# A change to a kernel

A Trainium2 kernel in Tile. Each change is traced through the code before it is run; then its result is given, and at the end why.

## The inputs

From the reference program:

~~~python
D_MODEL = 1024
BATCH = 1
SEQ = 1024
DEPTH = 2
PLE_DIM = 256
N_EVEN = (DEPTH + 1) // 2
N_ODD = DEPTH // 2
A_WIDTH = D_MODEL // 2
A_GROUPS = 4
A_GROUP_DIM = A_WIDTH // A_GROUPS
A_CHUNK = 128
B_HEADS = 4
B_HEAD_DIM = (D_MODEL // 2) // B_HEADS
B_WIDTH = B_HEADS * B_HEAD_DIM
B_CONV = 4
B_CHUNK = 64
C_HEADS = 8
C_HEAD_DIM = D_MODEL // (2 * C_HEADS)
C_VALUE_DIM = 2 * C_HEAD_DIM
Q_BLOCK = 128
D_FF = 4 * D_MODEL
EVEN_IN = 2 * A_WIDTH + 4 * B_WIDTH + 2 * B_HEADS
NORM_EPS = 1e-6
RES_SCALE = 0.5
kernel_name = 'hybrid_gmlp_gdn_diffattn_trunk'
_drawn_inputs = setup_inputs
def setup_inputs(seed: int = 0) -> dict:
    key = jax.random.key(seed)
    ks = jax.random.split(key, 32)
    f32 = jnp.float32
    def normal(k, shape, scale):
        return jax.random.normal(k, shape, f32) * scale
    def gain(k, shape):
        return 1.0 + 0.1 * jax.random.normal(k, shape, f32)
    dt = jnp.exp(jax.random.uniform(ks[9], (N_EVEN, B_HEADS), f32,
                                    minval=math.log(1e-3), maxval=math.log(1e-1)))
    return {
        'x': normal(ks[0], (BATCH, SEQ, D_MODEL), 1.0),
        'p': normal(ks[1], (DEPTH, BATCH, SEQ, PLE_DIM), 1.0),
        'ln_mix_e': gain(ks[2], (N_EVEN, D_MODEL)),
        'w_in_e': normal(ks[3], (N_EVEN, D_MODEL, EVEN_IN), D_MODEL ** -0.5),
        'gmlp_v_gain': gain(ks[4], (N_EVEN, A_WIDTH)),
        'gmlp_ws': normal(ks[5], (N_EVEN, A_GROUPS, A_CHUNK, A_CHUNK), A_CHUNK ** -0.5),
        'gmlp_bs': gain(ks[6], (N_EVEN, A_GROUPS, A_CHUNK)),
        'gdn_conv': normal(ks[7], (N_EVEN, B_CONV, 3 * B_WIDTH), B_CONV ** -0.5),
        'gdn_a_log': jnp.log(jax.random.uniform(ks[8], (N_EVEN, B_HEADS), f32, minval=1.0, maxval=16.0)),
        'gdn_dt_bias': dt + jnp.log(-jnp.expm1(-dt)),
        'gdn_out_gain': gain(ks[10], (N_EVEN, B_HEAD_DIM)),
        'w_out_e': normal(ks[11], (N_EVEN, A_WIDTH + B_WIDTH, D_MODEL), (A_WIDTH + B_WIDTH) ** -0.5 * RES_SCALE),
        'ln_mix_o': gain(ks[12], (N_ODD, D_MODEL)),
        'w_qkv_o': normal(ks[13], (N_ODD, D_MODEL, 3 * C_HEADS * C_VALUE_DIM), D_MODEL ** -0.5),
        'attn_q_gain': gain(ks[14], (N_ODD, C_HEAD_DIM)),
        'attn_k_gain': gain(ks[15], (N_ODD, C_HEAD_DIM)),
        'diff_lambda': normal(ks[16], (N_ODD, 4, C_HEAD_DIM), 0.1),
        'attn_sub_gain': gain(ks[17], (N_ODD, C_VALUE_DIM)),
        'w_out_o': normal(ks[18], (N_ODD, C_HEADS * C_VALUE_DIM, D_MODEL), (C_HEADS * C_VALUE_DIM) ** -0.5 * RES_SCALE),
        'ln_mlp': gain(ks[19], (DEPTH, D_MODEL)),
        'w_mlp1': normal(ks[20], (DEPTH, D_MODEL, D_FF), D_MODEL ** -0.5),
        'w_mlp2': normal(ks[21], (DEPTH, D_FF, D_MODEL), D_FF ** -0.5 * RES_SCALE),
        'ln_ple': gain(ks[22], (DEPTH, D_MODEL)),
        'w_ple_gate': normal(ks[23], (DEPTH, D_MODEL, D_MODEL), D_MODEL ** -0.5),
        'w_ple_proj': normal(ks[24], (DEPTH, PLE_DIM, D_MODEL), PLE_DIM ** -0.5 * RES_SCALE),
    }
def setup_inputs(seed=0):
    import zlib
    import numpy as np
    out = dict(_drawn_inputs(seed))
    spreads = {}
    factors = {'gmlp_v_gain': 3.496,
     'attn_q_gain': 3.067,
     'attn_k_gain': 3.262,
     'ln_ple': 5.002,
     'diff_lambda': 3.143}
    for name, (base, spread) in spreads.items():
        noise = np.random.default_rng([zlib.crc32(name.encode()), seed]).standard_normal(out[name].shape)
        drawn = base * np.exp(spread * noise) if base else spread * noise
        out[name] = __import__('jax').numpy.asarray(drawn.astype(out[name].dtype))
    for name, factor in factors.items():
        out[name] = (out[name] * factor).astype(out[name].dtype)
    return out
~~~

## The kernel

This version passes the check below. Parts that the changes do not touch are left out, as marked.

~~~python
import contextlib
import functools
import itertools
import math
from contextlib import ExitStack
import concourse.bass as bass
import concourse.tile as tile
from concourse import mybir
from concourse.masks import make_identity
F32 = mybir.dt.float32
F32R = mybir.dt.float32r
AF = mybir.ActivationFunctionType
# ... lines 13 to 38 left out
SYSTEMS = "k0 k1,k2 k3 d0,d1 s0,d2 s1 k4,d3 s2 k5,s3 k6 k7,d4 d5,d6 s4,d7 s5,s6,s7,,,,".split(",")
# ... lines 40 to 42 left out
class Ordered:
# ... lines 44 to 48 left out
        self.lag, self.last, self.before = lag, None, [None] * lag
# ... lines 50 to 52 left out
    def behind(self, inst, mark):
        self.tc.add_manual_dep(inst.ins, mark, mybir.DependencyInfo(mybir.DependencyClass.NoSync, mybir.DependencyReason.DATA), reason="order of issue")
    def _next(self, inst):
        self.mark = inst.ins.name
# ... lines 57 to 72 left out
        self.tiles = []
# ... lines 74 to 81 left out
        raw = self.T.raw(ks.stop - ks.start, self.m)
# ... lines 83 to 85 left out
    def at(self, k, cols=slice(None)):
# ... lines 87 to 103 left out
class Trunk:
    def __init__(self, tc, ctx):
# ... lines 106 to 109 left out
        self.hp = ctx.enter_context(tc.tile_pool(name="hs", bufs=1))
        ctx.enter_context(tc.tile_pool(name="gap", bufs=1)).tile([P, 8], F32, name="gap")
        self.tp = ctx.enter_context(tc.tile_pool(name="tmp", bufs=TB))
        self.sp = ctx.enter_context(tc.tile_pool(name="small", bufs=2))
        self.rp = ctx.enter_context(tc.tile_pool(name="region", bufs=1))
# ... lines 115 to 135 left out
    def slot(self, tag, shape, dt=F32, name="s"):
# ... lines 137 to 145 left out
        return self.wp.tile([P, n, m], F32, tag="raw", name=self.nm("raw"), bufs=RB)
    def parts(self, raw, lo_engine):
        hi, lo = (self.wp.tile(list(raw.shape), F32R, tag="w", name=self.nm("w"), bufs=WB) for _ in range(2))
        self.split(raw, hi, lo, lo_engine)
        self.low_mark = self.split_mark
# ... lines 151 to 241 left out
    def split(self, src, hi, lo, lo_engine=None):
        inst = self.nc.scalar.copy(hi, src)
        mark = self.casts.pop(0) if self.casts else None
        if mark:
            self.pe.behind(inst, mark)
# ... lines 247 to 250 left out
        self.split_mark = inst.ins.name
# ... lines 252 to 296 left out
    def mlp(self, x, x_tags, gain, w1, w2, gain_next, h_dram, p, last, side=iter(()), gates=iter(())):
# ... lines 298 to 307 left out
        def operands():
# ... lines 309 to 318 left out
            t1s = []
            def make_t4():
# ... lines 321 to 323 left out
                t1s.extend(tt(self.tmp(), x22[k], x11[k], ALU.subtract) for k in range(4))
                return t4
            def make_t1():
                b22.extend(self.split(x22[k], *self.hs_parts(1, 4 + k)) for k in range(4))
                return [self.split(t1s[k], *t) for k, t in enumerate(large((x_tags[0][1], x_tags[1][1])))]
# ... lines 329 to 340 left out
        def product(raws, b, ps=None):
# ... lines 342 to 344 left out
            for i in range(2):
                for k in range(4):
                    self.mm3(ps[i], [y[:, k % 2, i * P : (i + 1) * P] for y in a[k // 2]], b[k], new and k == 0, k == 3, not new)
                marks.append(self.pe.mark)
# ... lines 349 to 383 left out
        def fourth(c, s2):
            a12 = block(c, 0, 1)
            for i in range(2):
                tt(a12[i], a12[i], s2[i], ALU.subtract)
# ... lines 388 to 411 left out
        def rest(c):
            u, g11 = us.pop(c), g11s.pop(c)
            g12, g21, g22, v, g2 = work()
            s1, s2, s3, a22 = sums(c)
# ... lines 416 to 418 left out
            ps6 = product(s2, t2)
# ... lines 420 to 427 left out
            if not t1:
                t1.extend(make_t1())
            ps = product(s1, t1)
            plus(g22, v, ps)
            save(2, c, g22)
            product(fourth(c, s2), b22, ps)
# ... lines 434 to 444 left out
        def chained(c):
            u, g11, x = us.pop(c), g11s.pop(c), xs.pop(c)
            g12, g21, g22, v, g2 = work()
            s1, s2, s3, a22 = sums(c)
            product(s2, t2, x)
            for i in range(2):
                nc.scalar.copy(u[i], x[i])
            y = product(s1, t1)
# ... lines 453 to 466 left out
            product(fourth(c, s2), b22, y)
# ... lines 468 to 479 left out
        t4, t1, b22 = [], [], []
# ... lines 481 to 509 left out
        def left(n, kt):
# ... lines 511 to 520 left out
            if n == 3:
                s4 = load2(raw(), 0, 1, kt)
                tt(s4, s4, keep[0, kt], ALU.add)
                return tt(s4, s4, keep[1, kt], ALU.subtract)
# ... lines 525 to 528 left out
        def product2(n, ps, new=False, beside={}):
            for kt in range(NK):
# ... lines 531 to 545 left out
                marks.append(self.pe.mark)
        def add(m0, h, ps, done=lambda m, h: None):
# ... lines 548 to 569 left out
        if last:
# ... lines 571 to 574 left out
            self.mlp_mark = self.pe.mark
            add(0, 1, x, square)
        else:
            product2(2, y, True)
            add(0, 1, y, square)
            both = self.slot("B", [P, 2, HT], F32, "t1")
            t1 = [both[:, 0], both[:, 1], self.slot("d0", [P, HT], F32, "t1"), self.sp.tile([P, HT], F32, tag="rb1", name=self.nm("t1"), bufs=1)]
            def make_t1(k):
                nc.scalar.activation(t1[k], acc[k][0], AF.Copy, scale=gain_next[:, k : k + 1])
                nc.vector.scalar_tensor_tensor(t1[k], acc[k][1], gain_next[:, k : k + 1], t1[k], ALU.mult, ALU.subtract)
                self.hs_new[1][k] = self.split(t1[k], *self.hs_parts(1, k))
# ... lines 586 to 588 left out
            self.mlp_mark = self.pe.mark
            add(4, 1, x, put)
            self.t1 = t1
# ... lines 592 to 610 left out
        raw = self.tmp().rearrange("p (k m) -> p k m", k=2)
# ... lines 612 to 617 left out
    def ple(self, pT, acc, wpj, gain, gain_next, h_dram):
        nc = self.nc
        R = range(4)
        t1 = self.t1
        rings = itertools.cycle((("w", WB), ("raw", RB), ("w", WB), ("raw", RB), ("w", WB)))
        hs, rb, sqs = list(self.hs), list(self.rb), self.sqs[1]
        b11, b21, t1s, b22 = hs[0][0:4], hs[0][4:], hs[1][0:4], hs[1][4:]
# ... lines 625 to 637 left out
        def scaled(out, m, h, b, op):
            nc.vector.scalar_tensor_tensor(out, acc[m][h], gain[:, m : m + 1], b, ALU.mult, op)
            return out
        def right(half, k0, make):
            return [self.split(make(k), *self.hs_parts(half, k0 + k)) for k in R]
# ... lines 643 to 673 left out
        t2s = right(0, 0, lambda k: scaled(t1[k], 4 + k, 1, t1[k], ALU.subtract))
# ... lines 675 to 678 left out
        for q in R:
            nc.scalar.copy(w[q], product(q, a[5], t1s, bank(), True))
        a[7] = load(7)
        def make_t3(k):
            z = self.tmp()
            nc.scalar.activation(z, acc[k][1], AF.Copy, scale=gain[:, k : k + 1])
            return scaled(z, 4 + k, 1, z, ALU.subtract)
        t3s = right(0, 4, make_t3)
        t4s = right(1, 0, lambda k: scaled(t1[k], 4 + k, 0, t1[k], ALU.subtract))
# ... lines 688 to 712 left out
                put(m, 1)
        self.hs[1] = self.hs_new[1]
    def values(self, acc, gain, w_qkv):
        nc = self.nc
        r = self.r
        R = range(4)
        a11, a12, a22 = self.hs[0][0:4], self.hs[0][4:], self.hs[1][4:]
        v_dram = self.dp.tile([NT, P, D], F32, name="v_dram")
        def tt(a, b, op=ALU.add, out=None):
            out = a if out is None else out
            nc.vector.tensor_tensor(out, a, b, op)
            return out
        def raw(j, l, k):
            t = self.raw(1, HT)
            c0 = 2 * D + l * HT
            nc.sync.dma_start(t[:, 0], w_qkv[(4 * j + k) * P : (4 * j + k + 1) * P, c0 : c0 + HT])
            return t[:, 0]
        def ring():
            return self.wp.tile([P, 1, HT], F32R, tag="w", name=self.nm("w"), bufs=WB)[:, 0]
        def right(make):
            return [self.split(make(k), ring(), ring()) for k in R]
        def place(tag):
            if tag[0] == "A":
                t = self.slot(tag, [P, 4, HT], F32R, "s")
                return [t[:, k] for k in R]
            return [self.slot(f"c{k}", [P, HT], F32R, "s") for k in R]
        def left(tags, ts):
            his, los = (place(t) for t in tags)
            return [self.split(ts[k], his[k], los[k]) for k in R]
        def scaled(out, m, h, b, op, mark=None):
            inst = nc.vector.scalar_tensor_tensor(out, acc[m][h], gain[:, m : m + 1], b, ALU.mult, op)
            if mark:
                self.pe.behind(inst, mark)
            return out
        def banks():
            return [self.mm_ps() for _ in R]
        def product(ps, a, b, new=False):
            for k in R:
                for q in R:
                    self.mm3(ps[q], [y[:, q * P : (q + 1) * P] for y in a[k]], b[k], new and k == 0, k == 3, not new)
        def copies(tiles, ps, h):
            for q in R:
                nc.scalar.activation(tiles[q], ps[q], AF.Copy, scale=r[h][:, q : q + 1])
        def store(i, l, q, t):
            nc.sync.dma_start(v_dram[4 * i + q, :, l * HT : (l + 1) * HT], t)
        def close(i, l, ps, plus):
            for q in R:
                t = self.tmp()
                nc.vector.scalar_tensor_tensor(t, ps[q], r[i][:, q : q + 1], plus[q], ALU.mult, ALU.add)
                store(i, l, q, t)
        b21 = right(lambda k: raw(1, 0, k))
        t1 = [self.slot(f"c{8 + k}", [P, HT], F32, "t1") for k in R]
        t2 = [self.slot(f"c{4 + k}", [P, HT], F32, "t2") for k in R]
        for k in R:
            tt(raw(0, 1, k), raw(0, 0, k), ALU.subtract, t1[k])
        x, y = banks(), banks()
        u = [self.slot(t, [P, HT], F32, "u") for t in ("c12", "c13", "d0")]
        u.append(self.sp.tile([P, HT], F32, tag="rb0", name=self.nm("u"), bufs=1))
        product(y, a12, b21, True)
        copies(u, y, 0)
        b11 = right(lambda k: raw(0, 0, k))
        for k in R:
            inst = nc.vector.tensor_tensor(t2[k], t1[k], raw(1, 1, k), ALU.subtract)
            self.pe.behind(inst, self.ple_mark)
        product(x, a11, b11, True)
        close(0, 0, x, u)
        self.pe.floor = self.pe.mark
        r[1] = self.rms(1, self.sqs[1], rows=False, pt=y[0])[0]
        self.pe.floor = None
        t4s = right(lambda k: tt(raw(1, 0, k), t2[k]))
        for k in R:
            nc.scalar.activation(acc[k][1], acc[k][1], AF.Copy, scale=gain[:, k : k + 1])
            scaled(acc[4 + k][1], 4 + k, 1, acc[k][1], ALU.add, self.split_mark)
        s1, s3, s4 = ([acc[m + k][h] for k in R] for m, h in ((4, 1), (0, 1), (4, 0)))
        product(y, a22, t4s, True)
        s2 = [scaled(self.slot(f"c{k}", [P, HT], F32, "s2"), k, 0, s1[k], ALU.subtract) for k in R]
        s2s = left(("A4", "A5"), s2)
        t2s = right(lambda k: t2[k])
        mark = self.split_mark
        w = [self.sp.tile([P, HT], F32, tag=n, name=self.nm("w"), bufs=1) for n in ("rb1", "sqs0", "sqs1")]
# ... lines 793 to 805 stand in the diff
        def make_t3(k):
            b = raw(1, 1, k)
            self.pe.behind(nc.vector.tensor_tensor(b, b, raw(0, 1, k), ALU.subtract), mark)
            return b
        s3s = left(("A4", "A5"), s3)
        t3s = right(make_t3)
        product(x, s3s, t3s)
        close(1, 1, x, t)
        close(1, 0, x, w)
        s4s = left(("A3", "A2"), s4)
        b22 = right(lambda k: raw(1, 1, k))
        product(y, s4s, b22)
        close(0, 1, y, u)
        return v_dram
    def ple_out(self, pT, acc, gain, wg, wpj, out):
        nc = self.nc
        o = out.rearrange("(t p) f -> p t f", p=P)
        rh = self.sp.tile([P, NT], F32, tag="rh", name=self.nm("rh"))
        nc.vector.tensor_scalar(rh[:, 0:4], self.r[0], 0.5, None, ALU.mult)
        a11, a12, a22 = self.hs[0][0:4], self.hs[0][4:], self.hs[1][4:]
        R = range(4)
        def tt(out, a, b, op):
            nc.vector.tensor_tensor(out, a, b, op)
            return out
        def scaled(out, m, h, b, op):
            nc.vector.scalar_tensor_tensor(out, acc[m][h], gain[:, m : m + 1], b, ALU.mult, op)
            return out
        def raw(j, l, k):
            t = self.raw(1, HT)
            nc.sync.dma_start(t[:, 0], wg[(4 * j + k) * P : (4 * j + k + 1) * P, l * HT : (l + 1) * HT])
            return t[:, 0]
        def right(n, make):
            b = []
            for k in R:
                src = make(k)
                if n % 2:
                    hi, lo = (self.slot(f"c{2 * k + i}", [P, HT], F32R, "w") for i in range(2))
                else:
                    hi, lo = (self.wp.tile([P, 1, HT], F32R, tag="w", name=self.nm("w"), bufs=WB)[:, 0] for _ in range(2))
                b.append(self.split(src, hi, lo))
            return b
        def left(half, k0, make):
            return [self.split(make(k), *self.hs_parts(half, k0 + k)) for k in R]
        def weight_p(l):
            ws = []
            for k in range(2):
                t = self.raw(1, HT)
                nc.sync.dma_start(t[:, 0], wpj[k * P : (k + 1) * P, l * HT : (l + 1) * HT])
                if k:
                    hi, lo = (self.slot(f"c{12 + i}", [P, HT], F32R, "wp") for i in range(2))
                else:
                    both = self.slot("B", [P, 2, HT], F32R, "wp")
                    hi, lo = both[:, 0], both[:, 1]
                ws.append(self.split(t[:, 0], hi, lo))
            return ws
        def product(q, a, b, ps=None):
            new = ps is None
            ps = self.mm_ps() if new else ps
            for k in R:
                self.mm3(ps, [y[:, q * P : (q + 1) * P] for y in a[k]], b[k], new and k == 0, k == 3, not new)
            return ps
        def projected(i, q, wp, cols=slice(0, HT)):
            pp = self.aux_ps()
            for k in range(2):
                self.mm3(pp[:, cols], [x[:, q * P : (q + 1) * P] for x in pT[i][k]], [x[:, cols] for x in wp[k]], k == 0, k == 1)
            return pp
        def transposed(i, l, q):
            pt = self.aux([P, HT], "tr", "tr")
            for m in R:
                self.pe.transpose(pt[:, m * P : (m + 1) * P], acc[4 * l + m][i][:, q * P : (q + 1) * P], self.ident)
            return pt
        def others(i, l, q, wp):
            return projected(i, q, wp), transposed(i, l, q)
        def gate(i, q, ps, plus, cols=slice(0, HT)):
            y = self.tmp()
            if plus is not None:
                tt(y[:, cols], plus[:, cols], ps[:, cols], ALU.add)
                ps = y
            nc.scalar.activation(y[:, cols], ps[:, cols], AF.Tanh, scale=rh[:, 4 * i + q : 4 * i + q + 1])
            return y
# ... lines 886 to 891 left out
        b11 = right(0, lambda k: raw(0, 0, k))
        b21 = right(1, lambda k: raw(1, 0, k))
# ... lines 894 to 911 left out
        t4s = right(2, make_t4)
# ... lines 913 to 915 left out
        s1, s2 = ([self.hp.tile([P, HT], F32, tag=f"{n}1{k}", name=self.nm("s")) for k in R] for n in ("hi", "lo"))
        for k in R:
            z = self.tmp()
            nc.scalar.activation(z, acc[k][1], AF.Copy, scale=gain[:, k : k + 1])
            scaled(s1[k], 4 + k, 1, z, ALU.add)
            scaled(s2[k], k, 0, s1[k], ALU.subtract)
        s2s = left(0, 0, lambda k: s2[k])
        t2s = right(3, lambda k: t2[k])
# ... lines 924 to 931 left out
        def make_s3(k):
            z = self.tmp()
            nc.scalar.activation(z, acc[k][1], AF.Copy, scale=gain[:, k : k + 1])
            return scaled(z, k, 0, z, ALU.subtract)
        t3s = right(4, make_t3)
# ... lines 937 to 945 left out
        t1s = right(5, make_t1)
# ... lines 947 to 950 left out
        s4s = left(0, 4, lambda k: scaled(s2[k], 4 + k, 0, s2[k], ALU.add))
        b22 = right(6, lambda k: raw(1, 1, k))
        wp = weight_p(1)
        pss = []
        for q in R:
            pss.append(product(q, s1s, t1s))
# ... lines 957 to 963 left out
        self.pe.floor = self.pe.mark
# ... lines 965 to 971 left out
    def load_x(self, rows, half, gain, h_dram, first_gain=None):
# ... lines 973 to 991 left out
        if not half:
            early = [bank(0), bank(1)]
            for ts, n in ((range(2), WAIT[0]), (range(2, 4), WAIT[1])):
                for k in range(2):
                    turn(k, early[k], ts)
                self.pe.floor = self.pe.mark
                if first_gain:
                    first_gain()
                    self.pe.floor = self.pe.mark
                    first_gain = None
                self.idle(n)
                self.pe.floor = self.pe.mark
# ... lines 1004 to 1206 left out
                c0 = self.sp.tile([P, 4], F32, tag="c0", name=self.nm("c0"))
# ... lines 1208 to 1211 left out
                f = self.sp.tile([P, 4], F32, tag="of", name=self.nm("of"))
# ... lines 1213 to 1240 left out
        waiting = []
# ... lines 1242 to 1341 left out
    def mix_out(self, h, acc, w_out, h_dram, gain_next, k0=0, late=0):
# ... lines 1343 to 1386 left out
        if h == 0:
            if not k0:
                self.rb[0] = self.rms(0, self.sqs[0], far=True)[1]
            def norm(mark=None):
                lows = []
                for m in range(KT):
# ... lines 1393 to 1396 left out
                    elif mark:
                        self.pe.behind(inst, mark)
# ... lines 1399 to 1401 left out
            if k0:
                with self.tc.high_priority(EARLY):
                    r0 = self.rms(0, self.sqs[0], rows=False)[0]
                    self.ones_mark = self.pe.mark
                def rows_first():
                    self.pe.floor = self.pe.mark
                    self.rb[0] = self.row(0, r0)
                    self.rb_mark = self.pe.mark
# ... lines 1410 to 1418 left out
    def even_mix(self, first, rows_of_rest, rest_of_x, w_in, ws, bs, conv, a_log, dt_bias, v_gain, o_gain, masks, w_out, gain_next, h_dram):
# ... lines 1420 to 1749 left out
        def solve():
# ... lines 1751 to 1767 left out
            for j in range(1, 31):
# ... lines 1769 to 1772 left out
                if j % 3 == 1:
                    self.pe.behind(inst, self.pe.mark)
# ... lines 1775 to 1782 left out
        def merge():
# ... lines 1784 to 1793 left out
            for p in (1, 0):
# ... lines 1795 to 1803 left out
                last = self.pe.mark
# ... lines 1805 to 1813 left out
            for p in range(2):
# ... lines 1815 to 1818 left out
                last = self.pe.mark
# ... lines 1820 to 1832 left out
            last = self.pe.mark
            yield
            z = flat(d).rearrange("p (i n j) -> p i n j", i=2, j=64)
            for i in (1, 0):
# ... lines 1837 to 1839 left out
                last = self.pe.mark
# ... lines 1841 to 1975 left out
        def run(g, slot=True):
# ... lines 1977 to 1987 left out
        def chunk(st, front, n, parts=SLOTS):
            gens = dict(s=st, p=front)
            for what, units in zip(parts, share(n, len(parts))):
                for g in what:
                    run(gens[g], False)
                    self.pe.floor = self.pe.mark
# ... lines 1994 to 2146 left out
~~~

## The check

Each version is built for the chip and then run in the instruction-level simulator with its race detector on. The run must end, and the outputs must be finite and agree with the reference within bounds. A version can fail by a data race, a semaphore race, a deadlock, NaN or inf, wrong values, a read of memory that it has not written, or a refusal by the build. The simulator fills memory that was never written with NaN and refuses most reads of bytes that still belong to an earlier tile. Tile gives a tile its slot at its first write; tiles of one tag take their slots in the order in which the code first writes them, while other ready work may be reordered; a deadlock over slots is found when the kernel is built.

## Change 1, to the kernel above

~~~diff
--- before.py
+++ after.py
@@ -793,13 +793,15 @@
         w.append(self.slot("c4", [P, HT], F32, "w"))
         copies(w, y, 1)
         for k in R:
-            scaled(s4[k], 4 + k, 0, s2[k], ALU.add, mark)
-        for k in R:
             scaled(s3[k], k, 0, s3[k], ALU.subtract, mark)
         product(x, s2s, t2s)
         copies(u, x, 0)
+        t1s = right(lambda k: t1[k])
+        mark = self.split_mark
+        for k in R:
+            scaled(s4[k], 4 + k, 0, s2[k], ALU.add, mark)
         s1s = left(("A0", "c"), s1)
-        t1s = right(lambda k: t1[k])
+        mark = self.split_mark
         product(y, s1s, t1s, True)
         t = [self.slot(f"c{8 + k}", [P, HT], F32, "t") for k in R]
         copies(t, y, 1)
~~~

### Trace

1. The diff, in order.
 - The loop `scaled(s4[k], 4 + k, 0, s2[k], ALU.add, mark)` moves from before the `s3` loop to after `copies(u, x, 0)`. It touches `acc[4+k][0]` and reads `s2` in tags `c0` to `c3`.
 - `t1s = right(lambda k: t1[k])` moves ahead of `s1s`. It writes eight tiles of tag `w` and reads `t1` in `c8` to `c11`.
 - `mark = self.split_mark` appears after `t1s`, and the `s4` loop uses it.
 - `mark = self.split_mark` appears after `s1s`. The later `make_t3` sees it.
 - No shape, PSUM tile, DMA or pool changes.

2. Do the `s4` and `s3` loops depend on each other? `s1, s3, s4` are `acc[4+k][1]`, `acc[k][1]`, `acc[4+k][0]`. For k=0, the `s3` op writes `acc[0][1]` from `acc[0][0]` and itself. The `s4` op writes `acc[4][0]` from itself and `s2[0]`. For k=3 the indices are 3 and 7. No operand of one is written by the other, so their exchange changes no value. The factor `gain[:, 4+k]` still goes with `acc[4+k][0]`.

3. Does anything between the old and new place of `s4` read or destroy its inputs? In between are the `s3` loop, `product(x, s2s, t2s)`, `copies(u, x, 0)` and `t1s`. The product reads the split tiles in `A4`, `A5` and the ring. The copies write `u` (`c12`, `c13`, `d0`, `rb0`). The ring splits write tag `w`. None writes `c0` to `c3` or `acc[4+k][0]`. The first reader of the finished `s4` is `s4s = left(("A3", "A2"), s4)`, far below.

4. The risky neighbour is `s1s = left(("A0", "c"), s1)`, because `place("c")` takes `c0` to `c3`, the tags holding `s2`. Is `s2` still needed when those are rewritten? Its readers are `s2s = left(("A4", "A5"), s2)` and the `s4` loop. In the new text the `s4` loop stands directly before `s1s`, so the release of each `c{k}` waits for the `s4[k]` read and comes before the new first write. Had the loop gone below `s1s`, this would fail; it did not.

5. `A0` is also rewritten by `s1s`. Which tile it held is set in lines left out. The `acc` accesses of the `s3` and `s4` loops both remain ahead of `s1s`, and `s1` itself is read at the same place relative to `A0`. So no access of an `acc` tile has crossed the first write of `A0`.

6. Order in the ring `w`: it was `t2s` (8 tiles), `t1s` (8), `t3s` (8), `b22` (8). `s2s`, `s1s` and `s3s` take `A` and `c` tags, so moving `t1s` past `s1s` leaves the ring's order as it was. Could `t1s` wait for something that waits for it? If `WB` is at least eight, it can only wait in the ring for releases of tiles from the earlier groups. The latest of those is `t2s`, read by `product(x, s2s, t2s)`, which needs `s2s`, `t2s` and banks `x`. Neither `s4` nor `s1s` is an input of that product.

7. The new edge here: `s4` goes behind the last low split of `t1s`; as before, `s1s` low parts wait for `s4` by the slots, and `product(y, s1s, t1s, True)` waits for both. The chain is `t2s` product, `t1s`, `s4`, `s1s`, product on `y`. It runs only forward in the text. `behind` records `NoSync`, so it replaces no semaphore; the data dependences of `s4` on `s2` and `acc` are still tracked by their own accesses.

8. `make_t3` closes over `mark` and is called after the second assignment, so its subtraction goes behind the last split of `s1s` instead of `t2s`. Can `s1s` need a raw tile of `t3`? It reads `acc` and writes `A0` and `c0` to `c3`, with no raw tile. The raw ring's own order is unchanged: pairs for `t3`, then `b22`. No cycle appears.

9. `t1` in `c8` to `c11` is replaced by `t`, written by `copies(t, y, 1)`. The `t1s` reads now come still earlier, so that release is safe. `c4` went to `w` after `t2s` read `t2`, which is not moved.

10. PSUM: `product(x, s2s, t2s)`, `copies(u, x, 0)`, `product(y, s1s, t1s, True)` and `copies(t, y, 1)` keep their order. `copies(w, y, 1)` still precedes the new group on `y`, whose first matmul starts afresh.

11. `split` pops `self.casts` if any remain; what it holds here is in lines left out. A popped mark adds only an ordering edge and changes no operand.

12. No fault was found. The riskiest access is the low part of `s1s` over `s2` in `c0` to `c3`, closed by the `s4` loop standing just above `s1s = left(("A0", "c"), s1)`. The forecast is a pass: the same values with a different issue order.

Verdict before the run: it passes the check (chance of passing: 95 in 100).

### Result

The version passed the check. It also gave the right result on a Trainium2 chip.

## Why change 1 passed

A near version deadlocked:

~~~text
DeadlockException: Deadlock detected!
Tile ql_2804_13434 (needed by I-13436, InstMemset from kernel.py::1112) is waiting for a slot of tag 'c13' of pool 'region' (bufs=1); all of that tag's slots are held by u_2687_12781.
Tile ql_2805_13435 (needed by I-13437, InstMemset from kernel.py::1112) is waiting for a slot of tag 'd0' of pool 'region' (bufs=1); all of that tag's slots are held by u_2688_12782.
Tile raw_2787_13339 (needed by I-13340, InstDMACopy from kernel.py::728) is waiting for a slot of tag 'raw' of pool 'w' (bufs=8); all of that tag's slots are held by raw_2761_13221, raw_2762_13223, raw_2765_13230, raw_2766_13232, raw_2769_13239, raw_2770_13241, raw_2773_13248, raw_2774_13250.
[cut]
~~~

From that version to this one:

~~~diff
--- before.py
+++ after.py
@@ -798,8 +798,9 @@
         copies(u, x, 0)
         t1s = right(lambda k: t1[k])
-        s1s = left(("A0", "c"), s1)
         mark = self.split_mark
         for k in R:
             scaled(s4[k], 4 + k, 0, s2[k], ALU.add, mark)
+        s1s = left(("A0", "c"), s1)
+        mark = self.split_mark
         product(y, s1s, t1s, True)
         t = [self.slot(f"c{8 + k}", [P, HT], F32, "t") for k in R]
~~~

The easiest place to break is `s1s = left(("A0", "c"), s1)`. The low parts of `s1s` go to the tiles of `place("c")` and first write `c0` to `c3`, which hold `s2`; those slots are freed only after the last reader of `s2`, the call `scaled(s4[k], 4 + k, 0, s2[k], ALU.add, mark)`.

In this version that loop stands above `s1s`, and its `mark` is the last low split of `t1s`. Nothing it waits for needs `s1s`.

The near version put `s1s` first and took `mark = self.split_mark` after it. Each `s4[k]` was then behind the last low split of `s1s`. That split needs `c3`, held by `s2[3]` until `s4[3]` reads it. This cycle follows from the printed code once `split_mark` names the low part, as `self.low_mark = self.split_mark` in `parts` indicates; the line of `split` that writes `lo` is left out.

The message, which is cut, does not print `c0` to `c3`. It shows consequences: `u` holds `c13` and `d0` until `close(0, 1, y, u)`, which cannot come, and eight `raw` tiles are held. Those are likely the four pairs of `make_t3`, also behind that mark. The rule that slots are given at first write comes from the stated Tile behaviour; that they are freed after the last accessor is not in that statement.

In the starting kernel the `s4` loop stood above `s1s` too, with the mark of `t2s`.

The trace in hindsight. Step 4 decided it: the `s4` loop reads `s2` before `s1s` takes `c0` to `c3`. It foresaw failure in the other order, but not what makes the failure certain: `mark` would name a split of `s1s` itself. Step 7 gives the sound chain, and step 6's four groups of eight ring tiles recount correctly.

Step 4's "this would fail" is too wide: with the mark of `t1s`, a loop below `s1s` would, in the printed lines, wait for nothing that `s1s` writes, and ready work may be reordered. Step 5 on the earlier holder of `A0` and step 11 on `self.casts` rested on left-out lines. The passing build and run settle that neither breaks this version.

To carry over. When a loop ordered by a mark is moved around splits that reuse the slots it reads, check that the mark does not name an instruction that waits for those slots, and that the last read of the old tiles does not come behind the new tiles' writes.
